# A change to a kernel

A Trainium2 kernel in raw Bass for eight cores. Each change is traced through the code before it is run; then its result is given, and at the end why.

## The inputs

From the reference program:

~~~python
D_MODEL = 2048
BATCH = 8
SEQ = 2048
DEPTH = 1
HEAD_DIM = 128
N_HEADS_TOTAL = D_MODEL // HEAD_DIM
N_FOX_HEADS = N_HEADS_TOTAL // 2
N_SWA_HEADS = N_HEADS_TOTAL - N_FOX_HEADS
N_SWA_KV_HEADS = max(1, N_SWA_HEADS // 4)
SWA_WINDOW = 128
Q_BLOCK = 128
D_FF = 4 * D_MODEL
ROPE_THETA = 10000.0
NORM_EPS = 1e-6
FOX_W = N_FOX_HEADS * HEAD_DIM
SWA_Q_W = N_SWA_HEADS * HEAD_DIM
SWA_KV_W = N_SWA_KV_HEADS * HEAD_DIM
MIX_W = FOX_W + SWA_Q_W
IN_SPLITS = [FOX_W, FOX_W, FOX_W, N_FOX_HEADS, SWA_Q_W, SWA_KV_W, SWA_KV_W]
IN_PROJ_W = sum(IN_SPLITS)
N_MOD = 6
kernel_name = "hymba_fox_swa_sink_hybrid"
def setup_inputs(seed: int = 0) -> dict:
    key = jax.random.key(seed)
    ks = jax.random.split(key, 16)
    f32 = jnp.float32
    D = D_MODEL
    def nrm(k, shape, s):
        return jax.random.normal(k, shape, f32) * s
    return {
        "x": nrm(ks[0], (BATCH, SEQ, D), 1.0),
        "c": nrm(ks[1], (BATCH, D), 1.0),
        "w_mod": nrm(ks[2], (DEPTH, D, N_MOD * D), D ** -0.5),
        "b_mod": nrm(ks[3], (DEPTH, N_MOD * D), 0.02),
        "g_pre_mix": 1.0 + nrm(ks[4], (DEPTH, D), 0.02),
        "g_post_mix": 1.0 + nrm(ks[5], (DEPTH, D), 0.02),
        "w_in": nrm(ks[6], (DEPTH, D, IN_PROJ_W), D ** -0.5),
        "b_forget": jax.random.uniform(ks[7], (DEPTH, N_FOX_HEADS), f32, 1.0, 5.0),
        "swa_sinks": nrm(ks[8], (DEPTH, N_SWA_HEADS), 0.5),
        "w_out": nrm(ks[9], (DEPTH, MIX_W, D), MIX_W ** -0.5),
        "g_pre_mlp": 1.0 + nrm(ks[10], (DEPTH, D), 0.02),
        "g_post_mlp": 1.0 + nrm(ks[11], (DEPTH, D), 0.02),
        "w_up": nrm(ks[12], (DEPTH, D, D_FF), D ** -0.5),
        "w_down": nrm(ks[13], (DEPTH, D_FF, D), D_FF ** -0.5),
    }
~~~

## The kernel

This version passes the check below. Parts that the changes do not touch are left out, as marked.

~~~python
import numpy as np
import ml_dtypes
import concourse.bass as bass
import concourse.mybir as mybir
from contextlib import ExitStack
from concourse.bass_utils import run_bass_kernel_spmd
F32 = mybir.dt.float32
BF16 = mybir.dt.bfloat16
AF = mybir.ActivationFunctionType
ALU = mybir.AluOpType
D = 2048
S = 2048
KC = 16
NT = 4
TS = 512
# ... lines 16 to 29 left out
class Marks:
# ... lines 31 to 42 left out
    def up(self, name, *key):
        s = self.sem(name)
        self.n[name] += 1
        self.value[(name,) + key] = self.n[name]
        return s, 1
    def up16(self, name, *key):
        s = self.sem(name)
        self.n[name] += 16
        self.value[(name,) + key] = self.n[name]
        return s, 16
    def at(self, name, *key):
        if self.known is None:
            return self.sem(name), 1
        return self.sem(name), self.known[(name,) + key]
# ... lines 57 to 82 left out
class Tile:
    __slots__ = ("n", "bank", "kind", "w", "t", "idx", "dst", "bias", "last")
# ... lines 85 to 368 left out
    def fox(segs, after=None):
# ... lines 370 to 478 left out
def program(nc, stack, known, T):
# ... lines 480 to 482 left out
    M = Marks(nc, stack, known)
    up, up16, at = M.up, M.up16, M.at
    B, bank = T["bufs"], T["banks"]
    mix, mixF, hT = B["mix"], B["mixF"], B["hT"]
# ... lines 487 to 510 left out
    Y = [B["Y0"], B["Y1"]]
# ... lines 512 to 527 left out
    before = {h: heads[i - 1] if i else None for i, h in enumerate(heads)}
# ... lines 529 to 846 left out
    def scalar(act):
# ... lines 848 to 952 left out
        def woevac(x):
            act.wait_ge(*at("pj_dve", x.n))
            square(Y[0][:, x.idx, :], accs[0], x.idx == 0, (0, 0, x.idx))
# ... lines 956 to 969 left out
        def norm_group(t, m):
            for what, i in GROUP[m]:
# ... lines 972 to 975 left out
                elif what == "p1":
# ... lines 977 to 981 left out
                    square(Y[t % 2][:, i, :], accs[1], i == 0, (t, 1, i))
                else:
# ... lines 984 to 986 left out
                    act.activation(out=h2w[:, i, :] if t == 2 else mix[:, i, tok(t)], in_=Y[t % 2][:, i, :], func=AF.Identity,
                                   bias=col(modT, 48 + i)).then_inc(*up("h2", t, i))
        for t in range(1, NT):
            for m in range(KC):
                norm_group(t - 1, m)
                for mm in ([m - 1] if 0 < m < KC - 1 else [m - 1, m] if m else []):
# ... lines 993 to 995 left out
                    square(Y[t % 2][:, mm, :], accs[0], mm == 0, (t, 0, mm))
        mlp_scalar(act, square)
    def vector(dve):
        def chunk(m):
# ... lines 1000 to 1002 left out
            dve.tensor_tensor(out=col(modT, 16 + m), in0=bank[MOD_BANK][:, 0:1], in1=col(bmod, 16 + m), op=ALU.add).then_inc(*up("mod1", m))
            dve.wait_ge(*at("mod1", m))
            dve.scalar_tensor_tensor(out=Av[:, 0, m:m + 1], in0=col(modT, 16 + m), scalar=1.0, in1=gv[:, 0, m:m + 1],
                                     op0=ALU.add, op1=ALU.mult).then_inc(*up("a0", m))
# ... lines 1007 to 1018 left out
        def evac(x):
# ... lines 1020 to 1022 left out
            elif x.kind in ("v", "sv"):
# ... lines 1024 to 1028 left out
                else:
                    if x.idx == 0:
                        dve.wait_ge(*at("bias_out", x.n))
                    dve.tensor_tensor(out=o, in0=src, in1=bsv[:, :].unsqueeze(1).broadcast_to([128, 2, 256]),
                                      op=ALU.add).then_inc(*up("pj_dve", x.n))
        def rope(x):
# ... lines 1035 to 1043 left out
            dve.scalar_tensor_tensor(out=cs[:, :], in0=bank[x.bank][:, :], scalar=col(bs, bi), in1=cosT[:, sl], op0=ALU.add,
                                     op1=ALU.mult).then_inc(*up("pj_dve", x.n))
            dve.scalar_tensor_tensor(out=rot[:, :], in0=rot[:, :], scalar=col(bsw, bi), in1=sinT[:, sl], op0=ALU.add,
# ... lines 1047 to 1050 left out
            dve.tensor_tensor(out=o, in0=cs[:, :], in1=rot[:, :], op=ALU.add).then_inc(*up("rope", i))
# ... lines 1052 to 1071 left out
        def fgp(t):
# ... lines 1073 to 1075 left out
            dve.tensor_tensor_scan(out=Cf[0:8, tok(t)], data0=rr[0:8, :], data1=lf[0:8, tok(t)],
                                   initial=Cf[0:8, t * TS - 1:t * TS] if t else 0.0, op0=ALU.mult, op1=ALU.add).then_inc(*up("cum", t))
# ... lines 1078 to 1085 left out
        def qkb(h, b):
# ... lines 1087 to 1089 left out
            dve.tensor_tensor(out=c, in0=c, in1=bank[b][:, 0:16].unsqueeze(2), op=ALU.add).then_inc(*up("ctok", "b", h))
# ... lines 1091 to 1093 left out
        def mod_fin(g):
# ... lines 1095 to 1098 left out
            dve.tensor_tensor(out=o, in0=src, in1=bb, op=ALU.add).then_inc(*up("mod_out", g))
# ... lines 1100 to 1104 left out
            elif g == 4:
                dve.scalar_tensor_tensor(out=Av[:, 2, :], in0=modT[:, 64:80], scalar=1.0, in1=gv[:, 2, :], op0=ALU.add,
# ... lines 1107 to 1126 left out
        def spv(g, n):
# ... lines 1128 to 1135 left out
            dve.tensor_tensor(out=quads((rr, qrot)[n % 2]), in0=quads(bank[DEN_BANK]),
                              in1=esink[:, 4 * g:4 * g + 4].unsqueeze(2).broadcast_to([128, 4, 128]), op=ALU.add).then_inc(*up("sden", g, n))
# ... lines 1138 to 1144 left out
        def woevac(x):
            dve.wait_ge(*at("pj", x.n, 1))
            dve.wait_ge(*at("wobc", x.idx))
            dve.tensor_scalar(out=Y[0][:, x.idx, :], in0=bank[x.bank][:, :], scalar1=col(wob, x.idx), scalar2=None,
                              op0=ALU.add).then_inc(*up("pj_dve", x.n))
# ... lines 1150 to 1159 left out
        def norm_group(t, m):
            y, x = Y[t % 2], Y[(t + 1) % 2]
            for what, i in GROUP[m]:
                if what == "p1":
                    if i == 0:
                        dve.wait_ge(*at("root", 2 * t))
                    if i % 4 == 0:
                        dve.wait_ge(*at(f"xr{i // 4}", t))
# ... lines 1168 to 1174 left out
                    dve.tensor_tensor(out=y[:, i, :], in0=bank[4][:, :], in1=x[:, i, :], op=ALU.add).then_inc(*up("x1", t, i))
                elif what == "p2":
                    if i == 0:
                        dve.wait_ge(*at("root", 2 * t + 1))
                    if i % 4 == 0:
                        dve.wait_ge(*at(f"x1s{i // 4}", t))
# ... lines 1181 to 1183 left out
        for t in range(1, NT):
            for m in range(KC):
                norm_group(t - 1, m)
                for mm in ([m - 1] if 0 < m < KC - 1 else [m - 1, m] if m else []):
# ... lines 1188 to 1190 left out
                    dve.tensor_scalar(out=Y[t % 2][:, mm, :], in0=bank[i % 4][:, :], scalar1=col(wob, mm), scalar2=None,
                                      op0=ALU.add).then_inc(*up("out_y", i))
# ... lines 1193 to 1201 left out
    def gpsimd(pool):
        def load(ring, slot, idx, key, freed):
# ... lines 1204 to 1210 left out
            pool.dma_start(out=weights[ring][slot][:, :], in_=src).then_inc(*up16(f"{ring}{slot}", idx))
        def rm_start():
            pool.dma_start(out=wfg[:, :], in_=T["wfg"]).then_inc(*up16("wfg"))
            for m in range(NRM):
                pool.dma_start(out=rm[m][:, :], in_=T["wMA"][m]).then_inc(*up16(f"rm{m}", m))
        def chunk(m):
            if m + NRM < KC:
                pool.wait_ge(*at("chunk", m))
                pool.dma_start(out=rm[m % NRM][:, :], in_=T["wMA"][m + NRM]).then_inc(*up16(f"rm{m % NRM}", m + NRM))
        def qh1():
            pool.dma_start(out=qh[1][:, :], in_=T["wA"][I_Q + 1]).then_inc(*up16("qh1"))
# ... lines 1222 to 1224 left out
        def wo_load():
            for m in range(KC):
                if m % 4 == 0:
                    pool.wait_ge(*at("pj", home[("k", 7, m // 4)].n, 3))
                pool.dma_start(out=WO[m][:, :], in_=T["wO"][m]).then_inc(*up16(f"wo{m // 4}", m))
        added = []
        def add(acc, key, squared=None):
# ... lines 1232 to 1236 left out
            pool.tensor_tensor(out=acc[:, :], in0=acc[:, :], in1=sqb[i % 2][:, :], op=ALU.add).then_inc(*up("sq_added", *key))
        def x_rest():
            pool.wait_ge(*at("pv", 7, 3, 15))
            pool.wait_ge(*at("mixw", 7, 3))
            for n in range(2):
                for h in range(2):
                    load_raw(pool, n, h)
        def woevac(x):
            if x.idx:
                add(accs[0], (0, 0, x.idx))
        pool.dma_start(out=qh[0][:, :], in_=T["wA"][I_Q]).then_inc(*up16("qh0"))
        todo = dict(load=load, rm_start=rm_start, chunk=chunk, qh1=qh1, gate=gate, wo_load=wo_load, x_rest=x_rest, woevac=woevac)
        for what, *a in steps:
            if what in todo:
                todo[what](*a)
        def norm_group(t, m):
            for what, i in GROUP[m]:
                if what == "p1" and i:
                    add(accs[1], (t, 1, i))
        for t in range(1, NT):
            for m in range(KC):
                norm_group(t - 1, m)
                for mm in ([m - 1] if 0 < m < KC - 1 else [m - 1, m] if m else []):
                    if mm:
                        add(accs[0], (t, 0, mm))
        mlp_gpsimd(pool, add)
    def sync(sp):
        def x_tile(t, q):
            sp.dma_start(out=xst[t % 2][:, 4 * q:4 * q + 4, :], in_=T["xP"][t][:, 4 * q:4 * q + 4, :]).then_inc(*up16(f"x{'AB'[t % 2]}{q}", t))
        def tables():
            sp.wait_ge(*at("rm2", 14))
            for q in range(4):
                sp.wait_ge(*at("z", 0, 4 * q + 3))
                x_tile(2, q)
            sp.wait_ge(*at("xA3", 2))
            for q in range(4):
                sp.wait_ge(*at("z", 1, 4 * q + 3))
                x_tile(3, q)
            sp.dma_start(out=sel4[:, :], in_=T["k_sel4"]).then_inc(*up16("tables", 0))
            sp.dma_start(out=selg[:, :], in_=T["k_selg"]).then_inc(*up16("tables", 1))
            sp.dma_start(out=bfg[0:8, :], in_=T["b_fg"]).then_inc(*up16("tables", 2))
            sp.dma_start(out=identF[0:8, :], in_=T["k_identf"]).then_inc(*up16("tables", 3))
            sp.dma_start(out=ident[:, :], in_=T["k_ident"]).then_inc(*up16("tables", 4))
            sp.dma_start(out=maskc[:, :], in_=T["k_maskc"]).then_inc(*up16("tables", 5))
            sp.dma_start(out=mswa[:, :], in_=T["k_maskswa"]).then_inc(*up16("tables", 6))
            sp.dma_start(out=sinks[:, :], in_=T["sinksB"]).then_inc(*up16("tables", 7))
        def fgp(t):
            sp.wait_ge(*at("cum", t))
            sp.dma_start(out=T["crow"][:, tok(t)], in_=Cf[0:8, tok(t)]).then_inc(*up16(f"crow{t}"))
        seen = {}
        def cf_(h, j, i):
            sp.wait_ge(*at(f"crow{j}"))
            if i not in seen and i == 2:
                sp.wait_ge(*at("smul", 1, 15))
            elif i in seen:
                sp.wait_ge(*at("sub", *last_of(seen[i])))
            seen[i] = (h, j)
            sp.dma_start(out=cf[i][:, :], in_=T["crow"][h:h + 1, tok(j)].broadcast_to([128, TS])).then_inc(*up16(f"cf{i}", h, j))
        def rope_tables():
            sp.wait_ge(*at("shb"))
            sp.dma_start(out=cosT[:, :], in_=T["k_cos"]).then_inc(*up16("rope_tables", 0))
            sp.dma_start(out=sinT[:, :], in_=T["k_sin"]).then_inc(*up16("rope_tables", 1))
        def x_again(t, q):
            sp.dma_start(out=Y[(t + 1) % 2][:, 4 * q:4 * q + 4, :], in_=T["xP"][t][:, 4 * q:4 * q + 4, :]).then_inc(*up16(f"xr{q}", t))
        def wo_load():
            sp.wait_ge(*at("pj", wo_n[0] - 1, 3))
            x_again(0, 0)
        def x_rest():
            sp.wait_ge(*at("pv", 7, 3, 15))
            for q in range(1, 4):
                x_again(0, q)
        sp.dma_start(out=cc[:, :], in_=T["c_col"]).then_inc(*up16("cc"))
        sp.dma_start(out=bmod[:, :], in_=T["b_modT"]).then_inc(*up16("params", 0))
        sp.dma_start(out=gv[:, :, :], in_=T["gvec"]).then_inc(*up16("params", 1))
        for t in range(2):
            for q in range(4):
                x_tile(t, q)
        todo = dict(tables=tables, fgp=fgp, cf=cf_, rope_tables=rope_tables, wo_load=wo_load, x_rest=x_rest)
        for what, *a in steps:
            if what in todo:
                todo[what](*a)
        def norm_group(t, m):
# ... lines 1319 to 1325 stand in the diff
                    if t == 2:
                        sp.dma_start(out=T["h2s"][0][:, i - 3:i + 1, :], in_=h2w[:, i - 3:i + 1, :]).then_inc(*up16("h2st2", i // 4))
        for t in range(1, NT):
            for m in range(KC):
                norm_group(t - 1, m)
        mlp_sync(sp)
    UNITS = [(kind, Tt, g, j) for Tt in range(2) for g in range(4) for kind in "UD" for j in range(8)]
    NU = len(UNITS)
    ORDER = (3, 4, 1, 5, 2, 6, 7)
    OPERAND = {1: "A", 2: "C", 3: "11", 4: "22", 5: "B", 6: "21", 7: "12"}
    raw = [B[f"raw{i}"] for i in range(2)]
    ws = {i: B[f"ws{i}"] for i in (3, 4, 1, 6, 7)}
    m3, sv, uv = B["m3"], B["sv"], B["uv"]
    y, h2t, accw = B["y"], B["h2t"], B["accw"]
    xslot = sqb + [B[f"xs{i}"] for i in range(6)]
    B12, B21, B22, B11 = range(4)
    LAST_UP = 55
    def sets(n):
        b = 4 * (n % 2)
        return {"Z": bank[b], "Y": bank[b + 1], "X": bank[b + 2], "W": bank[b + 3]}
    def bank_of(n, i):
        return sets(n)[{3: "Z", 5: "Z", 4: "Y", 2: "Y", 1: "X", 7: "X", 6: "W"}[i]]
    def a_in(nm, p):
        if nm == "11":
            return mix[:, 2 * p, 0:TS]
        if nm == "12":
            return mix[:, 2 * p + 1, 0:TS]
        if nm == "21":
            return mix[:, 2 * p, TS:2 * TS]
        if nm == "22":
            return mix[:, 2 * p + 1, TS:2 * TS]
        if nm == "A":
            return mix[:, 2 * p, 2 * TS:3 * TS]
        if nm == "B":
            return mix[:, 2 * p + 1, 2 * TS:3 * TS]
        return B["sC"][:, p, :]
    def hid(nm, j):
        return B[f"h{nm}_{j}"][:, :]
    def out_block(u, ij):
        return y[:, 2 * u[3] + int(ij[1]) - 1, int(ij[0]) - 1, :]
    def add_x(n):
        return range(4 * n - 4, 4 * n) if 1 <= n < 5 else ()
    def norm_in(n):
        return range(*{7: (0, 6), 8: (6, 12), 9: (12, 16)}.get(n, (0, 0)))
    def finished(n):
        if 65 <= n < 70:
            return range(3 * (n - 65), 3 * (n - 64) + (n == 69))
        return range(16 + 2 * (n - 70), 18 + 2 * (n - 70)) if 70 <= n < 78 else ()
    def last_group(n):
        return UNITS[n][0] == "D" and UNITS[n][2] == 3
    def xs_of(c):
        return xslot[c % 8 if c < 16 else c % 2]
    def xs_sem(c):
        i = c % 8 if c < 16 else c % 2
# ... lines 1380 to 1391 stand in the diff
        if Tt and what == "A" and p == 0:
            dve.wait_ge(*at("reload", 1))
        if Tt == 0 and what == "C" and p == 0:
            dve.wait_ge(*at("out", 2 * KC + 5))
        if what in "DE":
            dve.wait_ge(*at("in_sum", Tt, "C" if what == "D" else "B", p))
        o, a, b, op = {"A": ("A", "11", "22", ALU.add), "B": ("B", "11", "12", ALU.add), "C": ("C", "21", "22", ALU.add),
                       "D": ("21", "21", "11", ALU.subtract), "E": ("12", "12", "22", ALU.subtract)}[what]
        dve.tensor_tensor(out=a_in(o, p), in0=a_in(a, p), in1=a_in(b, p), op=op).then_inc(*up("in_sum", Tt, what, p))
    def weight_sum(dve, n, i):
        if n >= NU:
            return
        w = raw[n % 2]
        for h in range(2):
            dve.wait_ge(*at(f"raw{n % 2}{h}", n))
        if n:
            dve.wait_ge(*at("prod", n - 1, i))
        a, b, op = {3: (B12, B22, ALU.subtract), 4: (B21, B11, ALU.subtract), 1: (B11, B22, ALU.add), 6: (B11, B12, ALU.add),
                    7: (B21, B22, ALU.add)}[i]
        dve.tensor_tensor(out=ws[i][:, :], in0=w[:, a, :], in1=w[:, b, :], op=op).then_inc(*up("wsum", n, i))
    def load_raw(pool, n, h):
        if n >= NU:
            return
        kind, Tt, g, j = UNITS[n]
        src = T["wU"][8 * g + j, h] if kind == "U" else T["wD"][g, j, h]
        dst = raw[n % 2][:, 2 * h:2 * h + 2, :].rearrange("p a w -> p (a w)")
        pool.dma_start(out=dst, in_=src).then_inc(*up16(f"raw{n % 2}{h}", n))
    def mlp_tensor(pe):
        def bank_free(n, i):
            if n == 0:
                pe.wait_ge(*at("out_y", 2 * KC + 12 + (3, 4, 1, 6).index(i)))
                return
            if n == 1:
                pe.wait_ge(*{3: at("x1", 2, KC - 1), 4: at("y2", 1, KC - 1), 1: at("tmp", 2, KC - 1), 6: at("root", 6)}[i])
                return
            kind = UNITS[n - 2][0]
            if i == 3:
                pe.wait_ge(*at("c11", n - 2))
            elif i == 4:
                pe.wait_ge(*at("c22", n - 2))
            elif i == 1:
                pe.wait_ge(*(at("hidden", n - 2, "11") if kind == "U" else at("c11x", n - 2)))
                if n == 65:
                    pe.wait_ge(*at("root", 9))
            else:
                pe.wait_ge(*(at("hidden", n - 2, "22") if kind == "U" else at("c22w", n - 2)))
                if n in (7, 65):
                    pe.wait_ge(*at("root", 7 if n == 7 else 8))
        def product(n, i, pairs, begin=True, end=True):
            kind, Tt, g, j = UNITS[n]
            nm = OPERAND[i]
            w = raw[n % 2][:, B22 if i == 5 else B11, :] if i in (2, 5) else ws[i]
            first = i in (3, 4, 1, 6) and begin
            for p in pairs:
                if kind == "U" and (g, j) == (0, 0):
                    if i in (3, 4):
                        if p == 0 and i == 3:
                            pe.wait_ge(*(at("reload", 1) if Tt else at("h2", 1, KC - 1)))
                    else:
                        pe.wait_ge(*at("in_sum", Tt, {"21": "D", "12": "E"}.get(nm, nm), p))
                rhs = a_in(nm, p) if kind == "U" else hid(nm, p)
                ins = pe.matmul(bank_of(n, i)[:, :], lhsT=w[:, p * 128:p * 128 + 128], rhs=rhs, start=first and p == pairs[0], stop=end and p == pairs[-1], skip_group_check=i in (5, 2, 7))
            if end:
                ins.then_inc(*up("prod", n, i))
        def before(n, i):
            if i == 5:
                pe.wait_ge(*at("m3", n))
            elif i == 2:
                pe.wait_ge(*at("sum34", n))
            elif i == 7:
                pe.wait_ge(*at("wsum", n, 7))
                pe.wait_ge(*at("sum134", n))
        def totals(s, acc, where, key):
            pe.wait_ge(*key)
            pe.matmul(where[:, :], lhsT=onesF[:, :], rhs=acc[:, :], start=True, stop=True).then_inc(*up("total", s))
        def extra(n):
            w = sets(n + 1)
            if n == 0:
                pe.wait_ge(*at("y2", 2, KC - 1))
                totals(6, accs[0], w["W"], at("sq_added", 3, 0, KC - 1))
# ... lines 1472 to 1479 left out
        for n, (kind, Tt, g, j) in enumerate(UNITS):
            if kind == "D" and j == 0:
                pe.wait_ge(*at("hid_sum", n - 2, "E"))
                for i in (3, 4, 1, 6):
                    bank_free(n, i)
                    pe.wait_ge(*at("wsum", n, i))
# ... lines 1486 to 1494 left out
            for i in ORDER:
                if i in (3, 4, 1, 6):
                    bank_free(n, i)
                    pe.wait_ge(*at("wsum", n, i))
# ... lines 1499 to 1502 left out
        for s in (10, 11):
            totals(s, accs[s - 10], bank[s - 10], at("sq_added", NU - 1, ("22", "11")[11 - s]))
    def mlp_scalar(act, square):
# ... lines 1506 to 1509 left out
        def tail_square(n, ij):
            u = UNITS[n]
            hf = int(ij[0]) - 1
            b = out_block(u, ij)
            act.wait_ge(*at(f"c{ij}", n))
            square(b, accs[hf], u[3] == 0 and ij in ("12", "21"), (n, ij))
# ... lines 1516 to 1532 left out
        def extra(n):
            for i in add_x(n - 1):
# ... lines 1535 to 1537 left out
                square(Y[1][:, i, :], accs[1], i == 0, (3, 1, i))
            for i in norm_in(n - 1):
                act.wait_ge(*(at("y2late", i) if i % 2 else at("y2", 3, i)))
                act.activation(out=h2t[:, i, :], in_=Y[1][:, i, :], func=AF.Identity, bias=col(modT, 48 + i),
                               scale=Av[:, 2, i:i + 1] if i % 2 else 1.0).then_inc(*up("h2", 3, i))
        for n, (kind, Tt, g, j) in enumerate(UNITS):
# ... lines 1544 to 1549 left out
            act.wait_ge(*at("prod", n, 3))
# ... lines 1551 to 1554 left out
            if kind == "U":
                act.wait_ge(*at("prod", n, 5))
# ... lines 1557 to 1562 left out
                act.wait_ge(*at("prod", n, 2))
                act.wait_ge(*at("hidden", n, "12"))
                relu_square(n, "21", b["Y"], m3)
# ... lines 1566 to 1573 left out
        tail_square(NU - 1, "11")
        for s in (10, 11):
            root(s, bank[s - 10][:, :], accw[:, s - 10, :])
    def mlp_vector(dve):
        def y_free(n):
# ... lines 1579 to 1582 left out
            if Tt:
                dve.wait_ge(*at(f"stored{j // 2}", 0, 7))
# ... lines 1585 to 1590 left out
        def c11(n):
            u, b = UNITS[n], sets(n)
            dve.wait_ge(*at("prod", n, 7))
# ... lines 1594 to 1601 left out
            dve.tensor_tensor(out=o, in0=b["X"][:, :], in1=acc, op=ALU.add).then_inc(*up("c11x", n))
            dve.wait_ge(*at("c11x", n))
            dve.tensor_tensor(out=o, in0=o, in1=b["Z"][:, :], op=ALU.subtract).then_inc(*up("c11", n))
        def c22(n):
            u, b = UNITS[n], sets(n)
            dve.wait_ge(*at("prod", n, 6))
# ... lines 1608 to 1616 left out
            dve.tensor_tensor(out=o, in0=b["W"][:, :], in1=acc, op=ALU.add).then_inc(*up("c22w", n))
# ... lines 1618 to 1620 left out
            dve.tensor_tensor(out=o, in0=o, in1=b["Y"][:, :], op=ALU.subtract).then_inc(*up("c22", n))
        def c12(n, ij):
            u, b = UNITS[n], sets(n)["Z" if ij == "12" else "Y"]
            dve.wait_ge(*at("prod", n, 5 if ij == "12" else 2))
            o = out_block(u, ij)
            if u[2]:
                dve.wait_ge(*at(f"c{ij}", n - 16))
                dve.tensor_tensor(out=o, in0=b[:, :], in1=o, op=ALU.add).then_inc(*up(f"c{ij}", n))
            else:
                dve.tensor_copy(out=o, in_=b[:, :]).then_inc(*up(f"c{ij}", n))
        def sum134(n):
            dve.wait_ge(*at("prod", n, 1))
# ... lines 1633 to 1637 left out
            dve.tensor_tensor(out=uv[:, :], in0=sets(n)["X"][:, :], in1=sv[:, :], op=ALU.add).then_inc(*up("sum134", n))
        def sum34(n):
            dve.wait_ge(*at("prod", n, 4))
# ... lines 1641 to 1648 left out
            dve.tensor_tensor(out=sv[:, :], in0=sets(n)["Y"][:, :], in1=m3[:, :], op=ALU.add).then_inc(*up("sum34", n))
        def hid_sum(n, what):
            j = UNITS[n][3]
            o, a, b, op = {"A": ("A", "11", "22", ALU.add), "B": ("B", "11", "12", ALU.add), "C": ("C", "21", "22", ALU.add),
                           "D": ("21", "21", "11", ALU.subtract), "E": ("12", "12", "22", ALU.subtract)}[what]
            dve.wait_ge(*at("hidden", n, "22" if what == "C" else "11"))
            if what in "DE":
                dve.wait_ge(*at("hid_sum", n, "C" if what == "D" else "B"))
            dve.tensor_tensor(out=hid(o, j), in0=hid(a, j), in1=hid(b, j), op=op).then_inc(*up("hid_sum", n, what))
        def extra(n):
            for i in add_x(n):
                if i == 0:
                    dve.wait_ge(*at("root", 6))
                dve.wait_ge(*at("sq2", 3, 0, i))
                dve.scalar_tensor_tensor(out=Y[1][:, i, :], in0=Y[1][:, i, :], scalar=Av[:, 1, i:i + 1], in1=accs[0][:, :],
                                         op0=ALU.mult, op1=ALU.mult).then_inc(*up("tmp", 3, i))
            for i in norm_in(n):
                if i % 2:
                    continue
                if i == 0:
                    dve.wait_ge(*at("root", 7))
                    dve.wait_ge(*at("sq2", 3, 1, KC - 1))
                if i % 4 == 0:
                    dve.wait_ge(*at(f"x1s{i // 4}", 3))
                dve.scalar_tensor_tensor(out=Y[1][:, i, :], in0=Y[1][:, i, :], scalar=Av[:, 2, i:i + 1], in1=accs[1][:, :],
                                         op0=ALU.mult, op1=ALU.mult).then_inc(*up("y2", 3, i))
            for c in finished(n):
                if c < 2:
                    dve.wait_ge(*at("root", 8 + c))
                b = y[:, c // 2, c % 2, :]
                dve.scalar_tensor_tensor(out=b, in0=b, scalar=col(Av[:, 3, :], c // 2), in1=accs[c % 2][:, :], op0=ALU.mult,
                                         op1=ALU.mult).then_inc(*up("tmp", "y", c))
            if 56 <= n < 64:
                todo = [(what, p) for what in "ABCDE" for p in range(8)]
                for what, p in todo[5 * (n - 56):5 * (n - 55)]:
                    sum_in(dve, 1, what, p)
        for what in "BCDE":
            if what == "B":
                weight_sum(dve, 0, 1)
            if what == "D":
                weight_sum(dve, 0, 6)
            if what == "E":
                weight_sum(dve, 0, 7)
            for p in range(4 if what == "B" else 0, 8):
                sum_in(dve, 0, what, p)
        for n, (kind, Tt, g, j) in enumerate(UNITS):
            after_up = n > 0 and UNITS[n - 1][0] == "U"
            first_down = kind == "D" and j == 0
            if n:
                c11(n - 1)
            if first_down:
                for what in "CADBE":
                    hid_sum(n - 1, what)
            if n:
                weight_sum(dve, n, 7)
                weight_sum(dve, n, 6)
            if after_up and not first_down:
                hid_sum(n - 1, "C")
            sum34(n)
            if after_up and not first_down:
                for what in "ADBE":
                    hid_sum(n - 1, what)
            sum134(n)
            if kind == "D" and g:
                b = out_block(UNITS[n], "11")
                dve.wait_ge(*at("c11", n - 16))
                dve.tensor_tensor(out=b, in0=b, in1=sv[:, :], op=ALU.add).then_inc(*up("y_s", n))
                b = out_block(UNITS[n], "22")
                dve.wait_ge(*at("sum134", n))
                dve.wait_ge(*at("c22", n - 16))
                dve.tensor_tensor(out=b, in0=b, in1=uv[:, :], op=ALU.add).then_inc(*up("y_u", n))
            weight_sum(dve, n + 1, 3)
            weight_sum(dve, n + 1, 4)
            if kind == "D":
                if g == 0:
                    y_free(n)
                c12(n, "12")
            weight_sum(dve, n + 1, 1)
            if kind == "D":
                c12(n, "21")
            extra(n)
            c22(n)
        c11(NU - 1)
        for m in range(KC):
            if m == 0:
                for s in (10, 11):
# ... lines 1735 to 1744 stand in the diff
                if i % 4 == 0:
                    pool.wait_ge(*at(f"xr{i // 4}", 3))
                pool.wait_ge(*at("tmp", 3, i))
                pool.tensor_tensor(out=Y[1][:, i, :], in0=Y[1][:, i, :], in1=Y[0][:, i, :], op=ALU.add).then_inc(*up("x1late", i))
            for i in norm_in(n):
                if i % 2:
                    if i == 1:
                        pool.wait_ge(*at("root", 7))
                    if i % 4 == 1:
                        pool.wait_ge(*at(f"x1s{i // 4}", 3))
                    pool.wait_ge(*at("sq2", 3, 1, i))
                    pool.tensor_tensor(out=Y[1][:, i, :], in0=Y[1][:, i, :], in1=accs[1][:, :], op=ALU.mult).then_inc(*up("y2late", i))
        def finish(n):
            for c in finished(n):
                b = y[:, c // 2, c % 2, :]
                pool.wait_ge(*at(xs_sem(c), "x1", c))
                pool.wait_ge(*at("tmp", "y", c))
                pool.tensor_tensor(out=b, in0=b, in1=xs_of(c)[:, :], op=ALU.add).then_inc(*up("fin", c))
        for n, (kind, Tt, g, j) in enumerate(UNITS):
            if last_group(n - 1) and n:
                add(accs[0], (n - 1, "11"))
            if n + 2 < NU:
                pool.wait_ge(*at("wsum", n, 6 if n else 7))
                load_raw(pool, n + 2, 0)
            finish(n - 1)
            for i in add_x(n - 1):
                if i:
                    add(accs[1], (3, 1, i))
            if n + 2 < NU:
                pool.wait_ge(*at("prod", n, 2))
                load_raw(pool, n + 2, 1)
            if last_group(n):
                for ij in ("12", "21", "22"):
                    if j or ij == "22":
# ... lines 1779 to 1792 stand in the diff
        sp.wait_ge(*at("h2st2", 3))
        sp.wait_ge(*at("h2st3", 3))
        sp.wait_ge(*at("prod", LAST_UP, 7))
        for hf in range(2):
            sp.dma_start(out=mix[:, :, hf * TS:hf * TS + TS], in_=T["h2s"][hf]).then_inc(*up16("reload", hf))
        def x_load(c):
            if c == 0:
                for q in range(4):
                    sp.wait_ge(*at(f"x1s{q}", 3))
                sp.wait_ge(*at("sq_added", 63, "11"))
            if c == 2:
                sp.wait_ge(*at("prod", 63, 7))
            if c >= 8:
                sp.wait_ge(*at("fin", xs_before(c)))
            sp.dma_start(out=xs_of(c)[:, :], in_=T["x1s"][c % 2][:, c // 2, :]).then_inc(*up16(xs_sem(c), "x1", c))
        for c in range(8):
            x_load(c)
        for c in range(32):
            sp.wait_ge(*at("fin", c))
            sp.dma_start(out=T["outP"][c % 2][:, c // 2, :], in_=y[:, c // 2, c % 2, :]).then_inc(*up16(f"stored{c // 8}", 0, c % 8))
            if c < 10:
# ... lines 1814 to 1839 stand in the diff
        block.vector(vector)
        block.gpsimd(gpsimd)
        block.sync(sync)
    return M.value
def _consts():
    bf = ml_dtypes.bfloat16
    ident = np.eye(128, dtype=np.float32)
    kk = np.arange(128)[:, None]
    qq = np.arange(128)[None, :]
    maskc = np.where(kk <= qq, 0.0, MASKV).astype(np.float32)
    mask2 = np.where(kk > qq, 0.0, MASKV).astype(np.float32)
    maskswa = np.concatenate([maskc, mask2], axis=1)
    inv = (1.0 / (10000.0 ** (np.arange(64, dtype=np.float32) * (2.0 / 128)))).astype(np.float32)
    ang = (np.arange(S, dtype=np.float32)[None, :] * inv[:, None]).astype(np.float32)
    cos = np.cos(ang).astype(np.float32)
    sin = np.sin(ang).astype(np.float32)
    sel4 = np.zeros((128, 4), np.float32)
    for c in range(4):
        sel4[32 * c, c] = 1.0
    selg = np.zeros((128, 8), np.float32)
    for c in range(4):
        selg[32 * c:32 * c + 8] = np.eye(8, dtype=np.float32)
    return {
        "k_selg": selg, "k_ident": ident.astype(bf), "k_maskc": maskc.astype(bf), "k_maskswa": maskswa.astype(bf),
        "k_cos": np.concatenate([cos, cos], axis=0), "k_sin": np.concatenate([-sin, sin], axis=0),
        "k_identf": np.eye(8, dtype=np.float32), "k_sel4": sel4,
    }
def build():
    known = _build(None)[1]
    nc, again = _build(known)
    assert known == again
    return nc
def _build(known):
    nc = bass.Bass("TRN2", target_bir_lowering=False, dynamic_dma_scratch_size=SCRATCH)
    T = {}
    def din(name, shape, dt=F32):
        T[name] = nc.dram_tensor(name, list(shape), dt, kind="ExternalInput").ap()
    din("xP", [4, 128, KC, TS])
    din("c_col", [128, KC])
    din("wMA", [KC, 128, 2048])
    din("wMB", [D, 5 * D])
    din("b_modT", [128, 96])
    din("gvec", [128, 4, KC])
    din("wA", [36, 128, 2048])
    din("wfg", [128, KC * 32])
    din("k_selg", [128, 8])
    din("b_fg", [8, 2])
    din("sinksB", [128, 8])
    din("wO", [16, 128, 2048])
    din("wU", [32, 2, 128, 2048])
    din("wD", [4, 8, 2, 128, 2048])
    din("k_ident", [128, 128], BF16)
    din("k_maskc", [128, 128], BF16)
    din("k_maskswa", [128, 256], BF16)
    din("k_cos", [128, S])
    din("k_sin", [128, S])
    din("k_identf", [8, 8])
    din("k_sel4", [128, 4])
    T["outP"] = nc.dram_tensor("outP", [4, 128, KC, TS], F32, kind="ExternalOutput").ap()
    T["crow"] = nc.dram_tensor("crow", [8, S], F32).ap()
    T["x1s"] = nc.dram_tensor("x1s", [4, 128, KC, TS], F32).ap()
    T["h2s"] = nc.dram_tensor("h2s", [2, 128, KC, TS], BF16).ap()
    B = {}
    def buf(name, off, dims, dt):
        B[name] = nc.alloc_sbuf_tensor_at(name, [128] + list(dims), dt, offset=BASE + off)
        return off + int(np.prod(dims)) * (4 if dt == F32 else 2)
    MIX, H, RS = 0, 65536, 131072
    buf("mix", MIX, [16, S], BF16)
    buf("mixF", MIX, [16, 2, 512], F32)
    buf("xstA", MIX, [16, TS], F32)
    buf("cosT", MIX + 2 * 4096, [S], F32)
    buf("sinT", MIX + 4 * 4096, [S], F32)
    buf("vY", MIX + 6 * 4096, [16, 256], BF16)
    buf("hT", H, [NT, KC, TS], BF16)
    buf("xstB", MIX + 32768, [16, TS], F32)
    for i in range(16):
        buf(f"WO{i}", H + 4096 * i, [2048], BF16)
    o = RS
    for i in range(5):
        o = buf(f"ring{i}", o, [2048], BF16)
# ... lines 1920 to 1958 left out
    for i in range(2):
        o = buf(f"Y{i}", o, [16, TS], F32)
# ... lines 1961 to 1973 left out
    buf("xsC", H + 16384, [2, 2, TS], F32)
# ... lines 1975 to 1980 left out
    buf("xsR", RS + 65536, [2, 2, TS], F32)
# ... lines 1982 to 2001 left out
    with ExitStack() as stack:
        T["banks"] = [stack.enter_context(nc.psum_tensor(f"bank{i}", [128, 512], F32)) for i in range(8)]
# ... lines 2004 to 2045 left out
def kernel(**inputs):
# ... lines 2047 to 2049 left out
    outs = [np.asarray(r["outP"]).transpose(0, 3, 2, 1).reshape(S, D) for r in res.results]
    return np.stack(outs, axis=0).astype(np.float32)
~~~

## The check

Each version is built for the chip and then run in the instruction-level simulator with its race detector on. The run must end, and the outputs must be finite and agree with the reference within bounds. A version can fail by a data race, a semaphore race, a deadlock, NaN or inf, wrong values, a read of memory that it has not written, or a refusal by the build. The simulator fills memory that was never written with NaN and refuses most reads of bytes that still belong to an earlier tile.

## Change 1, to the kernel above

~~~diff
--- before.py
+++ after.py
@@ -1319,7 +1319,7 @@
             for what, i in GROUP[m]:
                 if what == "p1" and i % 4 == 3:
                     sp.wait_ge(*at("x1", t, i))
-                    sp.dma_start(out=T["x1s"][t][:, i - 3:i + 1, :], in_=Y[t % 2][:, i - 3:i + 1, :]).then_inc(*up16(f"x1s{i // 4}", t))
+                    sp.dma_start(out=(T["outP"] if t == 2 else T["x1s"])[t][:, i - 3:i + 1, :], in_=Y[t % 2][:, i - 3:i + 1, :]).then_inc(*up16(f"x1s{i // 4}", t))
                 if what == "p2" and i % 4 == 3 and t + 1 < NT:
                     sp.wait_ge(*at("h2", t, i))
                     x_again(t + 1, i // 4)
@@ -1380,12 +1380,6 @@
         return f"x{'AB'[i // 4]}{i % 4}"
     def xs_before(c):
         return c - 8 if c < 16 else (8 + c % 2 if c < 18 else c - 2)
-    xlast = [mixF[:, 2 * i:2 * i + 2, 0, :] for i in range(8)] + [B["xsC"][:, i, :, :] for i in range(2)] + [B["xsR"][:, i, :, :] for i in range(2)]
-    def x_sem(m):
-        return f"xr{m // 4 if m < 10 else 3}" if m < 12 else f"xB{m - 12}"
-    def x_in(m):
-        return at(x_sem(m), "last", (3, 7, 9, 11)[min(m // 4 if m < 10 else 3, 3)] if m < 12 else m, 1)
-    POOL_ADDS = (0, 3, 6, 9, 12)
     def sum_in(dve, Tt, what, p):
         if Tt == 0 and what == "A" and p == 0:
             dve.wait_ge(*at("h2", 1, KC - 1))
@@ -1735,10 +1729,6 @@
                     dve.wait_ge(*at("root", s))
                 dve.wait_ge(*at("scaled", NU - 1, "11"))
             dve.tensor_tensor(out=y[:, m, :, :], in0=y[:, m, :, :], in1=accw[:, :, :], op=ALU.mult).then_inc(*up("rmul", m))
-            if m not in POOL_ADDS:
-                dve.wait_ge(*x_in(m))
-                dve.wait_ge(*at("rmul", m))
-                dve.tensor_tensor(out=y[:, m, :, :], in0=y[:, m, :, :], in1=xlast[m % 12], op=ALU.add).then_inc(*up("last", m))
     def mlp_gpsimd(pool, add):
         def norm(n):
             for i in add_x(n):
@@ -1779,14 +1769,16 @@
                         add(accs[int(ij[0]) - 1], (n, ij))
             norm(n)
         add(accs[0], (NU - 1, "11"))
-        for m in POOL_ADDS:
-            pool.wait_ge(*x_in(m))
+        for q in range(4):
+            for t in (2, 3):
+                pool.wait_ge(*at(f"x1s{q}", t))
+        for m in range(KC):
             pool.wait_ge(*at("rmul", m))
-            pool.tensor_tensor(out=y[:, m, :, :], in0=y[:, m, :, :], in1=xlast[m % 12], op=ALU.add).then_inc(*up("last_pool", m))
+            pool.dma_start(out=T["outP"][2:4, :, m, :].rearrange("a p w -> p a w"), in_=y[:, m, :, :], accum_op=ALU.add).then_inc(*up16("stored_sum", m))
     def mlp_sync(sp):
         for q in range(4):
             sp.wait_ge(*at("x1late", 4 * q + 3))
-            sp.dma_start(out=T["x1s"][3][:, 4 * q:4 * q + 4, :], in_=Y[1][:, 4 * q:4 * q + 4, :]).then_inc(*up16(f"x1s{q}", 3))
+            sp.dma_start(out=T["outP"][3][:, 4 * q:4 * q + 4, :], in_=Y[1][:, 4 * q:4 * q + 4, :]).then_inc(*up16(f"x1s{q}", 3))
         for q in range(4):
             sp.wait_ge(*at("h2", 3, 4 * q + 3))
             sp.dma_start(out=T["h2s"][1][:, 4 * q:4 * q + 4, :], in_=h2t[:, 4 * q:4 * q + 4, :]).then_inc(*up16("h2st3", q))
@@ -1814,26 +1806,7 @@
                 x_load(c + 8)
             elif c >= 16 and c < 30:
                 x_load(c + 2)
-        def last_load(m):
-            if m == 0:
-                sp.wait_ge(*at("prod", NU - 9, 7))
-            if m == 10:
-                sp.wait_ge(*at("prod", NU - 2, 7))
-                sp.wait_ge(*at("wsum", NU - 2, 7))
-            if m >= 12:
-                sp.wait_ge(*(at("last_pool", m - 12) if m - 12 in POOL_ADDS else at("last", m - 12)))
-            for hf in range(2):
-                sp.dma_start(out=xlast[m % 12][:, hf, :], in_=T["x1s"][2 + hf][:, m, :]).then_inc(*up16(x_sem(m), "last", m, hf))
-        for m in range(12):
-            last_load(m)
-        for m in range(KC):
-            sp.wait_ge(*(at("last_pool", m) if m in POOL_ADDS else at("last", m)))
-            sp.dma_start(out=T["outP"][2][:, m, :], in_=y[:, m, 0, :]).then_inc(*up16(f"stored{m // 4}", 1, m, 0))
-            sp.dma_start(out=T["outP"][3][:, m, :], in_=y[:, m, 1, :]).then_inc(*up16(f"stored{m // 4}", 1, m, 1))
-            if m + 12 < KC:
-                last_load(m + 12)
-        for q in range(4):
-            sp.wait_ge(*at(f"stored{q}", 1, 4 * q + 3, 1))
+        sp.wait_ge(*at("stored_sum", KC - 1))
     with nc.Block() as block:
         block.tensor(tensor)
         block.scalar(scalar)
~~~

### Trace

1. The hunks, in order.
 - Sync `norm_group`: for t = 2 the store of Y[0] goes to `outP[2]` instead of `x1s[2]`; the semaphore `x1s{i // 4}` is unchanged.
 - Helpers `xlast`, `x_sem`, `x_in` and `POOL_ADDS` go.
 - Vector tail: the in-place add of the reloaded residual and its waits go; `rmul` stays.
 - Pool tail: the adds become waits on `x1s{q}` for t = 2 and 3, then sixteen accumulating DMAs of `y[:, m, :, :]` into `outP[2:4, :, m, :]`, on `stored_sum`.
 - `mlp_sync`, start: the t = 3 store goes to `outP[3]`.
 - `mlp_sync`, end: `last_load`, the final stores and the waits on `stored{q}` become one wait on `stored_sum`.

2. Redirected stores. `(T["outP"] if t == 2 else T["x1s"])[t]` runs for t = 0, 1, 2, because the outer loop calls `norm_group(t - 1, m)` for t = 1..3. It gives x1s[0], x1s[1], outP[2]. Both tensors are `[4, 128, KC, TS]` F32, so the slice `[:, i - 3:i + 1, :]` matches the [128, 4, 512] source. Does any reader still want x1s[2] or x1s[3]? `x_load` reads `T["x1s"][c % 2]`, only 0 and 1, and `last_load`, the sole printed reader of 2 and 3, is removed. The renamed bytes have no reader left behind.

3. Reuse of the sources Y[0] and Y[1]. The semaphore names and counts are as before: t = 0..3 give 16, 32, 48, 64 on each `x1s{q}`. The vector p2 waits, the even y2 waits and the Pool `y2late` waits therefore still cover the store's read of Y.

4. Can the new Pool wait for t = 2 be met by increments of t = 3? At q = 0 the wait is 48, then 64. The t = 3 store waits on `x1late`, which waits on `tmp` 3; the vector queue issues that in the MLP part, after its p2 groups of t = 2, which contain `dve.wait_ge(*at(f"x1s{i // 4}", t))` at i = 0, 4, 8, 12. All four semaphores have thus reached 48 before any t = 3 store is issued. The value 48 has a single set of causes, and 64 is the full total. The trips q = 1..3 are alike.

5. Store before accumulate in DRAM. The Trainium skill's DMA page warns that an accumulate reads its destination and writes later with nothing holding the bytes, so an earlier write must be waited for by semaphore. Pool waits for all eight stores (four q, t = 2 and 3) before its first accumulate. Those stores cover m = 0..15 of both outP[2] and outP[3], so every destination byte has been written and landed. No NaN fill is read.

6. Accumulate against accumulate. m = 0 names outP[2:4, :, 0, :], m = 7 names column block 7, m = 15 block 15. These are disjoint 2 KiB rows, and within one DMA (a, p, w) names each element once. Although several are in flight together, none shares a byte with another.

7. Shapes and legality. `T["outP"][2:4, :, m, :]` is [2, 128, 512]; rearranged it is [128, 2, 512], equal to `y[:, m, :, :]` given the vector's use of `y[:, m, :, :]` with `accw[:, :, :]`. The partition is dim 0 on the SBUF side. Both are F32, so no cast is involved. Accumulation is tied to SWDGE by the same page, and the issuer is `pool`. The last dim is contiguous, with 2 KiB runs and 128 as the slowest dim of both sides, hence 16 engines. The accumulate runs in HBM, which that page describes as possible.

8. Descriptor space. One DMA has 256 destination runs of 2 KiB, sixteen times. `SCRATCH` is set on a line left out, so the ring cannot be sized; `wo_load` already issues runs of four 128-row DMAs with no wait inside each run. The count per engine is about 16 destination runs plus a completion.

9. Is y final when the DMA reads it? Vector writes `y[:, m, :, :]` with `up("rmul", m)`, value m + 1; Pool waits 1, 8, 16 for m = 0, 7, 15. The removed add was the only later printed writer of that slice, and the next vector instruction writes m + 1. Its wait on `rmul` served that add's read-after-write and goes with it. `accw` is only read. Nothing overwrites y while the DMA reads it.

10. Values. Previously out = y·accw + x1 for t = 2, 3, with x1 taken from x1s in F32. Now x1 is already in outP and y·accw is added. Index a = 0 goes to outP[2] and a = 1 to outP[3], as in the old stores of `y[:, m, 0, :]` and `y[:, m, 1, :]`. The result is the same sum.

11. Removed loads. `last_load` wrote into mixF, xsC and xsR under waits on `prod` and `wsum`; the writes go with the waits. The later totals on `xr` and `xB` vanish together with `x_in`, their only printed waiter.

12. Completion at the end. `stored_sum` reaches 256 only when all sixteen DMAs have delivered 16 each, and `at("stored_sum", KC - 1)` is 256, the total, so shared in-flight counting cannot satisfy it early. What of the stores to outP[0] and outP[1], once followed by `stored{q}` waits? `y_free` with Tt = 1 waits `at(f"stored{j // 2}", 0, 7)`, j // 2 running over 0..3, each the last of its eight stores. Vector passes those long before rmul, so they are complete too.

13. Deadlock. Pool waits on x1s stores that Sync issued at the start of `mlp_sync`, and on rmul, which depends on roots 10 and 11. Those depend on `sq_added`; the last of it is Pool's `add(accs[0], (NU - 1, "11"))`, placed before the new waits. Sync's final wait needs only Pool. No cycle forms. Vector no longer waits on Sync at the end, which shortens the chain.

14. Weighing. The riskiest new access is the accumulate into outP[2:4] over earlier plain stores; `pool.wait_ge(*at(f"x1s{q}", t))` for both t closes it. What remains is unseen: the scratch size and the builder's handling of the accumulating form. No fault follows from the printed lines, so the version is expected to pass.

Verdict before the run: it passes the check (chance of passing: 84 in 100).

### Result

The version passed the check. It also gave the right result on a Trainium2 chip.

## Why change 1 passed

A near version failed with a semaphore race:

~~~text
SemaphoreRace: SP (I-32140) waits for semaphore $248 stored_sum >= 16, which can be met by Pool (I-31760) (incremented it to 16) and also by Pool (I-31766) (incremented it to 64): on hardware the wait may pass after either.
~~~

From that version to this one:

~~~diff
--- before.py
+++ after.py
@@ -1807,6 +1807,5 @@
             elif c >= 16 and c < 30:
                 x_load(c + 2)
-        for m in range(KC):
-            sp.wait_ge(*at("stored_sum", m))
+        sp.wait_ge(*at("stored_sum", KC - 1))
     with nc.Block() as block:
         block.tensor(tensor)
~~~

Sixteen accumulating DMAs share one semaphore, `stored_sum`, with no wait on it between them: Pool issues each after its own `rmul`. Sync's only wait on it is `sp.wait_ge(*at("stored_sum", KC - 1))`, whose value is 16 × 16 = 256. That is the sum of every increment, so nothing short of all sixteen completions can meet it.

The near version waited for `at("stored_sum", m)` in a loop: 16, 32, up to 256. The message names the first of these: `stored_sum >= 16` can be met by the increment to 16 and by one to 64. The rule comes from the message and agrees with the DMA page of the Trainium skill: increments of DMAs in flight on one semaphore mix, so an intermediate count does not say which DMA landed. The near loop also ended at 256; whether its early waits would have hurt on a chip was not run.

The other risk, an accumulate over bytes still being stored, is closed by code: `pool.wait_ge(*at(f"x1s{q}", t))` for t in (2, 3) and four q precedes the first accumulate. The same skill page asks for that wait on an earlier writer of the bytes.

The trace in hindsight. Step 12 decided the case: the wait for 256 is the full total, "so shared in-flight counting cannot satisfy it early". Step 5 closed the accumulate after the plain stores, and step 4 the reuse of `x1s{q}` at 48 and 64. Step 8 rested on `SCRATCH`, set on a line left out, and step 4 takes the order of the p2 groups from `GROUP`, also left out. The pass settles the doubts left in steps 8 and 14: the build accepted the accumulating DMA and its descriptors, and the chip run gave the right result.

To carry over. When several DMAs in flight increment one semaphore, check that each wait on it counts every increment that is ordered neither after that wait nor after the increments the wait counts; and when an accumulating DMA replaces an add and a store, check that every earlier store to its destination is waited for first.
